# A change to a kernel

A Trainium2 kernel in Tile for eight cores. Each change is traced through the code before it is run; then its result is given, and at the end why.

## The inputs

From the reference program:

~~~python
D_MODEL = 1024
BATCH = 1
SEQ = 2048
DEPTH = 1
D_MIX = D_MODEL
D_MLSTM = D_MIX // 2
D_CONV = D_MIX - D_MLSTM
N_MLSTM_HEADS = 4
HEAD_DIM = D_MLSTM // N_MLSTM_HEADS
N_CONV_GROUPS = 4
CONV_GROUP_DIM = D_CONV // N_CONV_GROUPS
CONV_WIDTH = 31
QK_CONV_WIDTH = 4
CHUNK = 128
D_FF = 4 * D_MODEL
EPS = 1e-6
D_IN_PROJ = 4 * D_MLSTM + 2 * N_MLSTM_HEADS + 2 * D_CONV
kernel_name = "hybrid_mlstm_conformerconv_sqrelu_sandwich"
_drawn_inputs = setup_float32
def setup_float32(seed: int = 0) -> dict:
    key = jax.random.key(0)
    ks = jax.random.split(key, 20)
    f32 = jnp.float32
    def gain(k, shape):
        return (1.0 + 0.1 * jax.random.normal(k, shape)).astype(f32)
    def dense(k, shape, fan_in):
        return (jax.random.normal(k, shape) * fan_in ** -0.5).astype(f32)
    f_bias = jnp.linspace(3.0, 6.0, N_MLSTM_HEADS)[None, :] + 0.1 * jax.random.normal(ks[4], (DEPTH, N_MLSTM_HEADS))
    i_bias = 0.1 * jax.random.normal(ks[5], (DEPTH, N_MLSTM_HEADS))
    return {
        "x": jax.random.normal(ks[0], (BATCH, SEQ, D_MODEL), f32),
        "pre_mix_norm_w": gain(ks[1], (DEPTH, D_MODEL)),
        "w_in": dense(ks[2], (DEPTH, D_MODEL, D_IN_PROJ), D_MODEL),
        "qk_conv_w": dense(ks[3], (DEPTH, QK_CONV_WIDTH, 2 * D_MLSTM), QK_CONV_WIDTH),
        "qk_conv_b": (0.02 * jax.random.normal(ks[6], (DEPTH, 2 * D_MLSTM))).astype(f32),
        "gate_bias": jnp.concatenate([i_bias, f_bias], axis=-1).astype(f32),
        "mlstm_norm_w": gain(ks[7], (DEPTH, D_MLSTM)),
        "conv_w": dense(ks[8], (DEPTH, CONV_WIDTH, D_CONV), CONV_WIDTH),
        "conv_b": (0.02 * jax.random.normal(ks[9], (DEPTH, D_CONV))).astype(f32),
        "conv_norm_w": gain(ks[10], (DEPTH, D_CONV)),
        "conv_norm_b": (0.02 * jax.random.normal(ks[11], (DEPTH, D_CONV))).astype(f32),
        "w_out": dense(ks[12], (DEPTH, D_MIX, D_MODEL), D_MIX),
        "post_mix_norm_w": gain(ks[13], (DEPTH, D_MODEL)),
        "pre_mlp_norm_w": gain(ks[14], (DEPTH, D_MODEL)),
        "w_ff1": dense(ks[15], (DEPTH, D_MODEL, D_FF), D_MODEL),
        "w_ff2": dense(ks[16], (DEPTH, D_FF, D_MODEL), D_FF),
        "post_mlp_norm_w": gain(ks[17], (DEPTH, D_MODEL)),
    }
def setup_float32(seed=0):
    import zlib
    import numpy as np
    out = dict(_drawn_inputs(seed))
    spreads = {}
    factors = {'qk_conv_b': 4.72, 'conv_norm_b': 4.86}
    for name, (base, spread) in spreads.items():
        noise = np.random.default_rng([zlib.crc32(name.encode()), seed]).standard_normal(out[name].shape)
        drawn = base * np.exp(spread * noise) if base else spread * noise
        out[name] = __import__('jax').numpy.asarray(drawn.astype(out[name].dtype))
    for name, factor in factors.items():
        out[name] = (out[name] * factor).astype(out[name].dtype)
    return out
def setup_inputs():
    return {k: jnp.asarray(v).astype(jnp.bfloat16) for k, v in setup_float32(0).items()}
~~~

## The kernel

This version passes the check below. Parts that the changes do not touch are left out, as marked.

~~~python
import math
import numpy as np
import concourse.bass as bass
from concourse import mybir
from concourse.expressions import smax
from concourse.libnrt import PhysicalAddress
from concourse.replica_groups import get_dma_mask_from_physical, logical_to_physical_core_id
BF = mybir.dt.bfloat16
F32 = mybir.dt.float32
A = mybir.AluOpType
AF = mybir.ActivationFunctionType
ET = mybir.EngineType
EPS = 1e-6
GROUPS = [list(range(8))]
LNS = math.log(0.25 * 128.0 ** -0.5)
def input_shard_spec():
    return {}
def _bf16_table():
    t = np.zeros((128, 864), np.float32)
    t[:, 0:128] = np.eye(128)
    s = np.arange(128)
    t[:, 224:352] = np.where(s[:, None] > s[None, :], -1e30, 0.0)
    for h in range(4):
        for k in (h, 32 + h, 64 + h):
            t[k, 352 + 128 * h:352 + 128 * (h + 1)] = 1.0
    t[:, 128:192] = (s[:, None] % 64 == np.arange(64)[None, :])
    t[:, 192:224] = (s[:, None] % 32 == np.arange(32)[None, :])
    return t
def _rank_table():
    t = np.zeros((8, 128, 48), np.float32)
    for r in range(8):
        t[r, :, 0] = 1.0 if r > 0 else 0.0
        t[r, :, 8:16] = (np.arange(8) < r)[None, :]
        t[r, :, 16:24] = np.where(np.arange(8) < r, 0.0, -1e30)[None, :]
        for q in range(3):
            for h in range(4):
                t[r, 32 * q + h, 32 + 4 * q + h] = 1.0
        t[r, :, 24:28] = (np.arange(128)[:, None] == np.arange(4)[None, :])
    return t.reshape(8 * 128, 48)
def kernel(tc, ins, outs):
    nc = tc.nc
    out = outs[0]
    V, S, P, T = nc.vector, nc.scalar, nc.gpsimd, nc.tensor
# ... lines 44 to 46 left out
    w_in = ins["w_in"][0].rearrange("(k p) e -> p k e", p=128)
    w_out = ins["w_out"][0].rearrange("(k p) e -> p k e", p=128)
# ... lines 49 to 57 left out
    ):
        sb = tc.alloc_tile_pool(name="act1", bufs=1)
        def mm(name, shape=(128, 512)):
            return pmm.tile(list(shape), F32, tag="mm", name=name)
        warm = cst.tile([128, 8], F32, name="warm")
        V.memset(warm[:], 0.0)
        S.activation(warm[:, 0:1], warm[:, 1:2], AF.Softplus)
        wz = wk.tile([128, 512], BF, tag="jk", bufs=2, name="wz")
        V.memset(wz[:], 0.0)
        cw = cst.tile([32, 512], BF, name="cw")
        V.memset(cw[:], 0.0)
        halfc = cst.tile([128, 8], F32, name="halfc")
        V.memset(halfc[:], -0.5)
        pid = nc.sync.partition_id()
        xt = [sb.tile([128, 1024], BF, name=f"x{j}") for j in range(2)]
        xh = sb.tile([32, 1024], BF, name="xh")
# ... lines 74 to 76 left out
        rt = cst.tile([128, 48], F32, name="rt")
        nc.sync.dma_start(out=rt[:], in_=rt_d[bass.ds(pid * 128, 128), :])
        bi = cst.tile([128, 224], BF, name="bi")
        P.dma_start(out=bi[:], in_=bt_d[:, 0:224])
        ident, eye2, eye32 = bi[:, 0:128], bi[:, 128:192], bi[:, 192:224]
        def vec(nm):
            src = ins[nm][0]
            return src.rearrange("t (k p) -> (t k) p", p=128) if nm == "qk_conv_w" else src.rearrange("(k p) -> k p", p=128)
        vra = cst.tile([48, 128], BF, name="vra")
        vrb = cst.tile([24, 128], BF, name="vrb")
        for nm, o, n in (("pre_mix_norm_w", 0, 8), ("qk_conv_b", 8, 8), ("qk_conv_w", 16, 32)):
            P.dma_start(out=vra[o:o + n, :], in_=vec(nm))
        P.dma_start(out=cw[0:31, :], in_=ins["conv_w"][0])
        wg = cst.tile([128, 8, 8], BF, name="wg")
        nc.sync.dma_start(out=wg[:], in_=w_in[:, :, 2048:2056])
        def wload(src):
            t = wts.tile([128, 8, 512] if src.shape[1] == 8 else [128, 4, 1024], BF, tag="w", name="w")
            nc.sync.dma_start(out=t[:], in_=src)
            return t
        w_k = wload(w_in[:, :, 512:1024])
        gb = cst.tile([4, 2], BF, name="gb")
        nc.sync.dma_start(out=gb[:], in_=ins["gate_bias"][0].rearrange("(g h) -> h g", g=2))
        bt = cst.tile([128, 640], BF, name="bt")
        nc.sync.dma_start(out=bt[:], in_=bt_d[:, 224:864])
        maskneg = bt[:, 0:128]
        def sel(h):
            return bt[:, 128 + 128 * h:256 + 128 * h]
        w_v = wload(w_in[:, :, 1024:1536])
        for nm, o, n in (("mlstm_norm_w", 0, 4), ("conv_norm_w", 4, 4), ("conv_norm_b", 8, 4), ("pre_mlp_norm_w", 12, 8), ("conv_b", 20, 4)):
            nc.sync.dma_start(out=vrb[o:o + n, :], in_=vec(nm))
        w_q = wload(w_in[:, :, 0:512])
        w_ga = wload(w_in[:, :, 2568:3080])
        w_va = wload(w_in[:, :, 2056:2568])
        w_o = wload(w_in[:, :, 1536:2048])
        def pw_half(out_, in_, n=1):
            P.tensor_tensor(out_, in_, halfc[0:in_.shape[0], 0:n], A.pow)
        pwm = mm("pwm")
        for _ in range(10):
            T.matmul(pwm[:], wz[:, 0:128], wz[:], start=True, stop=True)
        hA = sb.tile([128, 5, 290], BF, name="hA")
        hB = sb.tile([128, 3, 290], BF, name="hB")
        def hT(k, a, b):
            return hA[:, k, a:b] if k < 5 else hB[:, k - 5, a:b]
        vt = cst.tile([128, 48], F32, name="vt")
        vt2 = cst.tile([128, 24], F32, name="vt2")
# ... lines 122 to 126 left out
        def pn_sq(i):
            t, p, _ = xs[i]
            ss = wk.tile([128, 2], F32, tag="ss", bufs=3, name="ss")
            jk = wk.tile([128, 512], BF, tag="jk", bufs=2, name="jk")
            jk2 = wk.tile([128, 512], BF, tag="jk2", bufs=1, name="jk2")
            S.activation(jk[0:p, :], t[:, 0:512], AF.Square, scale=1.0 / 32, accum_out=ss[0:p, 0:1])
            V.scalar_tensor_tensor(jk2[0:p, :], t[:, 512:1024], 1.0 / 1024, t[:, 512:1024], A.mult, A.mult, accum_out=ss[0:p, 1:2])
            ms = wk.tile([128, 2], F32, tag="ms", bufs=3, name="ms")
# ... lines 135 to 139 left out
        def pn_x(i):
            t, p, _ = xs[i]
            xq = wk.tile([128, 1024], BF, tag="xn", name="xq")
            V.tensor_scalar(xq[0:p, :], t[:], msq[i][0:p, 1:2], None, A.mult)
            xqs.append(xq)
        def pn_t(i):
            _, p, _ = xs[i]
            tp = ptp.tile([128, 5, 128], BF, tag="tp", name="tp")
            tq = pmm.tile([128, 3, 128], BF, tag="mm", name="tq")
            for k in range(8):
                dst = tp[:, k, 0:p] if k < 5 else tq[:, k - 5, 0:p]
                T.transpose(dst, xqs[i][0:p, 128 * k:128 * (k + 1)], bi[0:p, 0:p])
            tps.append((tp, tq))
        def pn_e(i):
            _, p, off = xs[i]
            for k in range(5, 8):
                S.activation(hB[:, k - 5, off:off + p], tps[i][1][:, k - 5, 0:p], AF.Copy, scale=pmw[:, k:k + 1])
            V.tensor_tensor(hA[:, :, off:off + p], tps[i][0][:, :, 0:p], pmw[:, 0:5].unsqueeze(2).to_broadcast([128, 5, p]), A.mult)
        pn_sq(0)
        pn_sq(1)
        pv = ptp.tile([128, 1024], BF, tag="tp", name="pv")
# ... lines 161 to 174 left out
        w2c = cst.tile([128, 16, 8], BF, name="w2c")
        S.activation(w2c[:], pw[:], AF.Copy, scale=0.5)
        WD = cst.tile([128, 16, 8, 32], BF, name="WD")
        def wd(g):
            P.tensor_tensor(WD[:, 4 * g:4 * g + 4].rearrange("p a b c -> p (a b) c"), eye32.unsqueeze(1).to_broadcast([128, 32, 32]),
                            w2c[:, 4 * g:4 * g + 4].rearrange("p a b -> p (a b)").unsqueeze(2).to_broadcast([128, 32, 32]), A.mult)
        I4 = rt[0:4, 24:28]
        S12 = rt[0:68, 32:44]
        gbf = cst.tile([4, 2], F32, name="gbf")
        gbn = cst.tile([4, 1], F32, name="gbn")
        zer = sb.tile([4, 256], F32, name="zer")
        P.memset(zer[:], 0.0)
        P.tensor_copy(gbf[:], gb[:])
        P.tensor_scalar(gbn[:], gbf[:, 1:2], -1.0, None, A.mult)
        pay = sb.tile([128, 4, 130], BF, name="pay")
        P.memset(pay[:], 0.0)
        R = sb.tile([128, 256], BF, name="R")
        P.memset(R[:], 0.0)
        va = sb.tile([128, 2, 4, 130], BF, name="va")
        P.memset(va[:, :, :, 128:130], 1.0)
        u = sb.tile([128, 4, 290], BF, name="u")
        P.memset(u[:, :, 288:290], 0.0)
        US = sb.tile([128, 16, 266], BF, name="US")
        ones4 = cst.tile([4, 128], F32, name="ones4")
        P.memset(ones4[:], 1.0)
        lns = cst.tile([128, 1], F32, name="lns")
        P.memset(lns[:], LNS)
        def row(name, n=256):
            return sb.tile([4, n], F32, name=name)
        pgi, pgf = mm("pgi", (4, 256)), mm("pgf", (4, 256))
        for c in range(2):
            for (pg, c0) in ((pgf, 4), (pgi, 0)):
# ... lines 207 to 211 left out
        stk = sb.tile([68, 256], F32, name="stk")
        P.memset(stk[:], 0.0)
        stk2 = sb.tile([68, 256], F32, name="stk2")
        P.memset(stk2[:], 0.0)
        aa, wrow = stk[0:4, :], stk[32:36, :]
        S.activation(sp[:], pgf[:], AF.Softplus, scale=-1.0, bias=gbn[:])
        V.tensor_tensor_scan(nb[:], sp[:], zer[:], 0.0, A.add, A.add)
        V.scalar_tensor_tensor(aa, pgi[:], gbf[:, 0:1], nb[:], A.add, A.add)
        V.tensor_tensor_scan(mm_[:], aa, aa, -1e30, A.max, A.max)
        sw = row("sw")
        V.tensor_scalar(sw[:], aa, mm_[:, 255:256], None, A.subtract)
        S.activation(wrow, sw[:], AF.Exp)
        gpay = sb.tile([4, 2], F32, name="gpay")
        P.tensor_tensor(gpay[:, 0:1], mm_[:, 255:256], nb[:, 255:256], A.subtract)
        P.tensor_scalar(gpay[:, 1:2], nb[:, 255:256], -1.0, None, A.mult)
        gev = sb.tile([4, 8, 2], F32, name="gev")
        every = sb.tile([128, 8, 520], BF, name="every")
        r1, r2 = row("r1"), row("r2")
        hi, mi = sb.tile([4, 256], BF, name="hi"), sb.tile([4, 256], BF, name="mi")
        P.tensor_scalar(hi[:], mm_[:], -1.0, None, A.mult)
        P.tensor_copy(R[0:4, :], hi[:])
        P.tensor_tensor(r1[:], mm_[:], hi[:], A.add)
        P.tensor_scalar(mi[:], r1[:], -1.0, None, A.mult)
        P.tensor_copy(R[32:36, :], mi[:])
        P.tensor_tensor(r2[:], r1[:], mi[:], A.add)
        P.tensor_scalar(R[64:68, :], r2[:], -1.0, None, A.mult)
        def qk_mm(w, h, ch):
            ps = mm("pqk")
            for k in range(8):
                T.matmul(ps[:, 0:259], w[:, k, 128 * h:128 * (h + 1)], hT(k, 29, 288), start=(k == 0), stop=(k == 7))
            z = wk.tile([128, 256], F32, tag="z", bufs=4, name="z")
            S.activation(z[:], ps[:, 0:256], AF.Identity, scale=qcw[:, ch:ch + 1], bias=qcb[:, ch:ch + 1])
            return ps, z
        def qk_tap(ps, z, ch, j):
            V.scalar_tensor_tensor(z[:], ps[:, j:j + 256], qcw[:, 8 * j + ch:8 * j + ch + 1], z[:], A.mult, A.add)
        def qk_act(z, dst):
            tq = wk.tile([128, 256], F32, tag="tq", name="tq")
            S.activation(tq[:], z[:], AF.Tanh, scale=0.5)
            V.scalar_tensor_tensor(dst, tq[:], 1.0, z[:], A.add, A.mult)
        def q_tile(h):
            ps, z = qk_mm(w_q, h, h)
            for j in range(1, 4):
                qk_tap(ps, z, h, j)
            qk_act(z, qT[:, h, :])
        kT = sb.tile([128, 4, 256], BF, name="kT")
        qT = sb.tile([128, 4, 256], BF, name="qT")
        for hp in range(2):
            pz = [qk_mm(w_k, 2 * hp + i, 4 + 2 * hp + i) for i in range(2)]
            for j in range(1, 4):
                for i in range(2):
                    qk_tap(*pz[i], 4 + 2 * hp + i, j)
            for i in range(2):
                qk_act(pz[i][1], kT[:, 2 * hp + i, :])
        wd(0)
        for c in range(2):
            ps = mm("pv_")
            for k in range(8):
                T.matmul(ps[:], hT(k, 32 + 128 * c, 160 + 128 * c), w_v[:, k, :], start=(k == 0), stop=(k == 7))
            S.copy(va[:, c, :, 0:128], ps[:].rearrange("p (h e) -> p h e", h=4))
        pc = mm("pc")
        for c in range(2):
            T.matmul(pc[:, 8 * c:8 * c + 8], stk[0:36, 128 * c:128 * c + 128], S12[0:36, 0:8], start=True, stop=True)
        pv2 = ptp.tile([128, 1024], BF, tag="tp", name="pv2")
        T.transpose(pv2[:, 0:24], vrb[:], bi[0:24, 0:24])
        acol = sb.tile([128, 2, 8], F32, name="acol")
        V.tensor_copy(acol[:].rearrange("p a b -> p (a b)"), pc[:, 0:16])
        S.copy(vt2[:], pv2[:, 0:24])
        def vg(g):
            pga, pva = mm("pga"), mm("pva")
            for (ps, w) in ((pga, w_ga), (pva, w_va)):
                for k in range(8):
                    T.matmul(ps[:, 0:288], w[:, k, 128 * g:128 * (g + 1)], hT(k, 0, 288), start=(k == 0), stop=(k == 7))
            th = wk.tile([128, 288], BF, tag="th", name="th")
            S.activation(th[:], pga[:, 0:288], AF.Tanh, scale=0.5)
            V.scalar_tensor_tensor(u[:, g, 0:288], th[:], 1.0, pva[:, 0:288], A.add, A.mult)
        uD = nc.dram_tensor("u_shift", [2, 256, 290], BF)
        def shift(g):
            d = uD[g // 2]
            nc.sync.dma_start(out=d.rearrange("(g p) t -> p g t", p=128), in_=u[:, g:g + 2, :])
            for s in range(4):
                nc.sync.dma_start(out=US[32 * s:32 * s + 32, 4 * g:4 * g + 8, :], in_=d.rearrange("(k p) t -> p k t", p=32)[:, :, 8 * s:8 * s + 266])
        EE = []
        for h in range(4):
            pe = mm("pe")
            T.matmul(pe[:, 0:256], sel(h), R[:, 0:256], start=True, stop=False)
            T.matmul(pe[:, 0:128], ident, maskneg, start=False, stop=True)
            T.matmul(pe[:, 256:384], sel(h), R[:, 128:256], start=True, stop=False)
            T.matmul(pe[:, 256:384], ident, maskneg, start=False, stop=True)
            E = sb.tile([128, 384], BF, name=f"E{h}")
            S.activation(E[:, 0:256], pe[:, 0:256], AF.Exp, bias=acol[:, 0, h:h + 1])
            S.activation(E[:, 256:384], pe[:, 256:384], AF.Exp, bias=acol[:, 1, h:h + 1])
            EE.append(E)
        vg(0)
        kw = sb.tile([128, 2, 4, 128], BF, name="kw")
        for c in range(2):
            tp = ptp.tile([128, 8, 128], BF, tag="tp", name="tpk")
            for h in range(4):
                T.transpose(tp[:, h, :], kT[:, h, 128 * c:128 * c + 128], ident)
            V.tensor_tensor(kw[:, c, :, :], tp[:, 0:4, :], acol[:, c, 4:8].unsqueeze(2).to_broadcast([128, 4, 128]), A.mult)
        q_tile(0)
        for hp in range(2):
            ps = mm("pst")
            for h2 in range(2):
                h = 2 * hp + h2
                for c in range(2):
                    T.matmul(ps[:, 129 * h2:129 * h2 + 129], kw[:, c, h, :], va[:, c, h, 0:129], start=(c == 0), stop=(c == 1))
            S.copy(pay[:, 2 * hp:2 * hp + 2, 0:129], ps[:, 0:258].rearrange("p (h e) -> p h e", h=2))
        with tc.collective(replica_groups=GROUPS, shared_outs=[gev[:], every[:]], sems=2) as cc:
            i0 = cc.remote_dma_broadcast_einops(gev[:], gpay[:], remote_sem=cc.sems[0], repeat="R p f -> S p R f")
            i1 = cc.remote_dma_broadcast_einops(every[:], pay[:].rearrange("p h e -> p (h e)"), remote_sem=cc.sems[1], repeat="R p f -> S p R f")
            cc.wait_inc(cc.sems[0], i0, acquire=[gev[:]])
            wd(1)
            cc.wait_inc(cc.sems[1], i1, acquire=[every[:]])
        wd(2)
        wd(3)
        vg(1)
        shift(0)
        pre, wl, suml, msk = (sb.tile([4, 8], F32, name=n) for n in ("pre", "wl", "suml", "msk"))
        Bv, Mv = gev[:, :, 1], gev[:, :, 0]
        z8 = cst.tile([4, 8], F32, name="z8")
        V.memset(z8[:], 0.0)
        V.tensor_tensor_scan(pre[:], Bv, z8[:], 0.0, A.add, A.add)
        V.tensor_tensor(msk[:], Bv, rt[0:4, 8:16], A.mult)
        pr = sb.tile([4, 2], F32, name="pr")
        V.tensor_reduce(pr[:, 0:1], msk[:], mybir.AxisListType.X, A.add)
        V.tensor_tensor(wl[:], Mv, pre[:], A.subtract)
        V.scalar_tensor_tensor(wl[:], wl[:], pr[:, 0:1], rt[0:4, 16:24], A.add, A.add)
        V.tensor_reduce(pr[:, 1:2], wl[:], mybir.AxisListType.X, A.max)
        V.tensor_tensor(pr[:, 1:2], pr[:, 1:2], pr[:, 0:1], A.max)
        wexp = sb.tile([4, 8], F32, name="wexp")
        V.tensor_scalar(suml[:], wl[:], pr[:, 1:2], None, A.subtract)
        S.activation(wexp[:], suml[:], AF.Exp)
        wdg = sb.tile([4, 8, 4], F32, name="wdg")
        V.tensor_tensor(wdg[:], wexp[:].unsqueeze(2).to_broadcast([4, 8, 4]), I4.unsqueeze(1).to_broadcast([4, 8, 4]), A.mult)
        q_tile(1)
        pwc = mm("pwc", (128, 32))
        T.matmul(pwc[:], ones4[:], wdg[:].rearrange("p a b -> p (a b)"), start=True, stop=True)
        wcol = sb.tile([128, 32], F32, name="wcol")
        V.tensor_copy(wcol[:], pwc[:])
        mt = row("mt")
        al, be, em = stk2[0:4, :], stk2[32:36, :], stk2[64:68, :]
        t1, t2, t3 = r1, r2, sw
        P.tensor_scalar(mt[:], mm_[:], pr[:, 1:2], None, A.max)
        P.tensor_tensor(t1[:], mm_[:], mt[:], A.subtract)
        P.tensor_scalar(t3[:], mt[:], pr[:, 1:2], None, A.subtract)
        P.tensor_tensor(t2[:], nb[:], mt[:], A.subtract)
        P.tensor_scalar(t2[:], t2[:], 80.0, None, A.min)
        vg(2)
        q_tile(2)
        for h in range(4):
            for r in range(7):
                o = i = every[:, r, 130 * h:130 * h + 130]
                wc = wcol[:, 4 * r + h:4 * r + h + 1]
                if h == 3 or (h == 1 and r % 2):
                    S.activation(o, i, AF.Copy, scale=wc)
                else:
                    V.tensor_scalar(o, i, wc, None, A.mult)
        vg(3)
        shift(2)
        q_tile(3)
        Cin = sb.tile([128, 4, 130], BF, name="Cin")
        for hp in range(2):
            pci = mm("pci")
            for r in range(7):
                T.matmul(pci[:, 0:260], ident, every[:, r, 260 * hp:260 * hp + 260], start=(r == 0), stop=(r == 6))
            V.tensor_copy(Cin[:, 2 * hp:2 * hp + 2, :].rearrange("p b e -> p (b e)"), pci[:, 0:260])
        S.activation(al, t1[:], AF.Exp, bias=lns[0:4, :])
        S.activation(be, t3[:], AF.Exp, scale=-1.0, bias=lns[0:4, :])
        S.activation(em, t2[:], AF.Exp)
        S.activation(warm[:, 2:3], warm[:, 1:2], AF.Silu)
        gate_t = cst.tile([1, 8], BF, name="gate_t")
        nc.sync.dma_start(out=gate_t[:], in_=every[0:1, 7, 0:8])
        w_ou = [wload(w_out[:, :, 512 * i:512 * (i + 1)]) for i in range(2)]
        xr = cst.tile([128, 4, 512], BF, name="xr")
        wpost = cst.tile([128, 512], BF, name="wpost")
        wpost2 = cst.tile([128, 512], BF, name="wpost2")
        for h in range(2):
            nc.sync.dma_start(out=xr[64 * h:64 * h + 64, :, :], in_=x[0, bass.ds(pid * 256, 256), 512 * h:512 * h + 512].rearrange("(t p) f -> p t f", p=64))
            nc.sync.dma_start(out=wpost[64 * h:64 * h + 64, :], in_=ins["post_mix_norm_w"][0:1, 512 * h:512 * h + 512].to_broadcast([64, 512]))
            nc.sync.dma_start(out=wpost2[64 * h:64 * h + 64, :], in_=ins["post_mlp_norm_w"][0:1, 512 * h:512 * h + 512].to_broadcast([64, 512]))
        w_1 = [wload(w1v[:, :, 512 * i:512 * (i + 1)]) for i in range(8)]
        w_2 = [wload(w2v[:, 4 * i:4 * i + 4, :]) for i in range(8)]
        EP = []
        for h in range(4):
            ps = mm("psc")
            T.matmul(ps[:, 0:256], kT[:, h, 0:128], qT[:, h, :], start=True, stop=True)
            T.matmul(ps[:, 256:384], kT[:, h, 128:256], qT[:, h, 128:256], start=True, stop=True)
            V.tensor_tensor(EE[h][:], ps[:, 0:384], EE[h][:], A.mult)
            EP.append(EE[h])
        pc2 = mm("pc2")
        for c in range(2):
            T.matmul(pc2[:, 12 * c:12 * c + 12], stk2[:, 128 * c:128 * c + 128], S12[:], start=True, stop=True)
        abe = sb.tile([128, 32], F32, name="abe")
        V.tensor_copy(abe[:, 0:24], pc2[:, 0:24])
        def abc(c, i, h=0, n=1):
            return abe[:, 12 * c + 4 * i + h:12 * c + 4 * i + h + n]
        tho = sb.tile([128, 2, 512], BF, name="tho")
        def ogate(c):
            ps = mm("po")
            for k in range(8):
                T.matmul(ps[:], hT(k, 32 + 128 * c, 160 + 128 * c), w_o[:, k, :], start=(k == 0), stop=(k == 7))
            S.activation(tho[:, c, :], ps[:], AF.Tanh, scale=0.5)
        cvb = sb.tile([128, 4, 256], BF, name="cvb")
        def dconv(g):
            ps = mm("pcv", (128, 256))
            for j in range(8):
                for b in range(4):
                    T.matmul(ps[32 * b:32 * b + 32, :], WD[:, 4 * g + b, j, :], US[:, 4 * g + b, 2 + j:258 + j], start=(j == 0), stop=(j == 7), tile_position=(0, 32 * b))
            S.activation(cvb[:, g, :], ps[:], AF.Identity, bias=cbv[:, g:g + 1])
        def cvtr(c, tp):
            for g in range(4):
                T.transpose(tp[:, 4 * c + g, :], cvb[:, g, 128 * c:128 * c + 128], ident)
        yT = cst.tile([128, 8, 256], BF, name="yT")
        def conv_stats(ps):
            st = wk.tile([128, 4, 6], F32, tag="cst_", name="st")
            mv = wk.tile([128, 4, 2], F32, tag="cmv_", name="mv")
            for g in range(4):
                V.bn_stats(st[:, g, :], ps[:, g, :])
            for g in range(4):
                V.bn_aggr(mv[:, g, :], st[:, g, :])
            rs = wk.tile([128, 12], F32, tag="rs", name="rs")
            V.tensor_scalar(rs[:, 0:4], mv[:, :, 1], EPS, None, A.add)
            pw_half(rs[:, 4:8], rs[:, 0:4], 4)
            return ps, mv, rs
        def conv_apply(ps, mv, rs):
            V.scalar_tensor_tensor(rs[:, 8:12], mv[:, :, 0], -1.0, rs[:, 4:8], A.mult, A.mult)
            zc = wk.tile([128, 512], BF, tag="zc", name="zc")
            for g in range(4):
                S.activation(zc[:, 128 * g:128 * g + 128], ps[:, g, :], AF.Identity, scale=rs[:, 4 + g:5 + g], bias=rs[:, 8 + g:9 + g])
            return zc
        def conv_out(c, zc):
            tp = ptp.tile([128, 8, 128], BF, tag="tp", name="tpc")
            for g in range(4):
                T.transpose(tp[:, g, :], zc[:, 128 * g:128 * g + 128], ident)
            for g in range(4):
                S.activation(yT[:, 4 + g, 128 * c:128 * c + 128], tp[:, g, :], AF.Silu, bias=cnb[:, g:g + 1], scale=cnw[:, g:g + 1])
        num = sb.tile([128, 2, 4, 130], F32, name="num")
        for h in range(4):
            pin, pit = mm("pin", (128, 2, 130)), mm("pit", (128, 2, 130))
            T.matmul(pit[:, 0, 0:129], EP[h][:, 0:128], va[:, 0, h, 0:129], start=True, stop=True)
            T.matmul(pit[:, 1, 0:129], EP[h][:, 128:256], va[:, 0, h, 0:129], start=True, stop=False)
            T.matmul(pit[:, 1, 0:129], EP[h][:, 256:384], va[:, 1, h, 0:129], start=False, stop=True)
            for c in range(2):
                T.matmul(pin[:, c, 0:129], qT[:, h, 128 * c:128 * c + 128], Cin[:, h, 0:129], start=True, stop=True)
            for c in range(2):
                tmp = wk.tile([128, 130], F32, tag="tmp", bufs=4, name="tmp")
                S.activation(tmp[:, 0:129], pin[:, c, 0:129], AF.Copy, scale=abc(c, 1, h))
                V.scalar_tensor_tensor(num[:, c, h, 0:129], pit[:, c, 0:129], abc(c, 0, h), tmp[:, 0:129], A.mult, A.add)
        def head_stats(c):
            st = wk.tile([128, 4, 6], F32, tag="cst_", name="st2")
            mv = wk.tile([128, 4, 2], F32, tag="cmv_", name="mv2")
            for h in range(4):
                V.bn_stats(st[:, h, :], num[:, c, h, 0:128])
            dn = wk.tile([128, 4], F32, tag="dn", name="dn")
            V.scalar_tensor_tensor(dn[:], num[:, c, :, 128], -1.0, num[:, c, :, 128], A.mult, A.max)
            for h in range(4):
                V.bn_aggr(mv[:, h, :], st[:, h, :])
            V.tensor_tensor(dn[:], dn[:], abc(c, 2, 0, 4), A.max)
            V.reciprocal(dn[:], dn[:])
            v2 = wk.tile([128, 16], F32, tag="vr2", name="v2")
            V.tensor_tensor(v2[:, 0:4], dn[:], dn[:], A.mult)
            V.tensor_tensor(v2[:, 0:4], v2[:, 0:4], mv[:, :, 1], A.mult)
            V.tensor_scalar(v2[:, 0:4], v2[:, 0:4], EPS, None, A.add)
            pw_half(v2[:, 4:8], v2[:, 0:4], 4)
            return mv, dn, v2
        def head_apply(c, mv, dn, v2):
            V.tensor_tensor(v2[:, 8:12], v2[:, 4:8], dn[:], A.mult)
            V.scalar_tensor_tensor(v2[:, 12:16], mv[:, :, 0], -1.0, v2[:, 8:12], A.mult, A.mult)
            hn = wk.tile([128, 512], BF, tag="hn", name="hn")
            for h in range(4):
                if h % 2:
                    V.tensor_scalar(hn[:, 128 * h:128 * h + 128], num[:, c, h, 0:128], v2[:, 8 + h:9 + h], v2[:, 12 + h:13 + h], A.mult, A.add)
                else:
                    S.activation(hn[:, 128 * h:128 * h + 128], num[:, c, h, 0:128], AF.Identity, scale=v2[:, 8 + h:9 + h], bias=v2[:, 12 + h:13 + h])
            return hn
        def head_gate(c, hn):
            ym = wk.tile([128, 512], BF, tag="ym", bufs=1, name="ym")
            V.scalar_tensor_tensor(ym[:], tho[:, c, :], 1.0, hn[:], A.add, A.mult)
            return ym
        def head_out(c, ym):
            tp = ptp.tile([128, 8, 128], BF, tag="tp", name="tpy")
            for h in range(4):
                T.transpose(tp[:, h, :], ym[:, 128 * h:128 * h + 128], ident)
            V.scalar_tensor_tensor(yT[:, 0:4, 128 * c:128 * c + 128], tp[:, 0:4, :], 0.5, mlw.unsqueeze(2).to_broadcast([128, 4, 128]), A.mult, A.mult)
        x1 = [cst.tile([128, 512], BF, name=f"x1_{t}") for t in range(4)]
        h2T = cst.tile([128, 8, 256], BF, name="h2T")
        pairm = cst.tile([128, 2, 64], F32, name="pairm")
        P.tensor_copy(pairm[:], eye2.unsqueeze(1).to_broadcast([128, 2, 64]))
        ssx = cst.tile([128, 4], F32, name="ssx")
        def pair_sum(ss, n=1):
            pp = ptp.tile([128, 512], F32, tag="tp", name="pp")
            T.matmul(pp[:, 0:n], pairm[:].rearrange("p a b -> p (a b)"), ss, start=True, stop=True)
            return pp[:, 0:n]
        def wout_mm(t, ps, ks):
            for k in ks:
                for i in range(2):
                    T.matmul(ps[64 * i:64 * i + 64, :], yT[:, k, 64 * t:64 * t + 64], w_ou[i][:, k, :], start=(k == 0), stop=(k == 7), tile_position=(0, 64 * i))
        def post_a(ps):
            ss = wk.tile([128, 1], F32, tag="ssp", bufs=3, name="ssp")
            jk = wk.tile([128, 512], BF, tag="jk", bufs=2, name="jkp")
            S.activation(jk[:], ps[:], AF.Square, scale=1.0 / 32, accum_out=ss[:])
            return ss
        def wout_post(t, ps, ss):
            pp = pair_sum(ss[:])
            ms = wk.tile([128, 2], F32, tag="ms", bufs=3, name="msp")
            V.tensor_scalar(ms[:, 0:1], pp, EPS, None, A.add)
            pw_half(ms[:, 1:2], ms[:, 0:1])
            tt = wk.tile([128, 512], BF, tag="tt", name="tt")
            V.scalar_tensor_tensor(tt[:], ps[:], ms[:, 1:2], wpost[:], A.mult, A.mult)
            V.tensor_tensor(x1[t][:], tt[:], xr[:, t, :], A.add)
            jk = wk.tile([128, 512], BF, tag="jk", bufs=2, name="jkx")
            S.activation(jk[:], x1[t][:], AF.Square, scale=1.0 / 32, accum_out=ssx[:, t:t + 1])
        def wout_tr(t):
            tp = ptp.tile([128, 4, 2, 64], BF, tag="tp", name="tp2")
            for k in range(4):
                T.transpose(tp[:, k].rearrange("p a b -> p (a b)"), x1[t][:, 128 * k:128 * (k + 1)], ident)
            V.tensor_tensor(h2T[:, :, 64 * t:64 * t + 64].rearrange("p (h k) t -> p h k t", h=2), tp[:].rearrange("p k h t -> p h k t"),
                            pmlp.rearrange("p (h k) -> p h k", h=2).unsqueeze(3).to_broadcast([128, 2, 4, 64]), A.mult)
        ogate(0)
        hs0 = head_stats(0)
        hs1 = head_stats(1)
        for g in range(4):
            dconv(g)
        hn0 = head_apply(0, *hs0)
        ym0 = head_gate(0, hn0)
        ptv = ptp.tile([128, 8, 128], BF, tag="tp", name="ptv")
        cvtr(0, ptv)
        cvtr(1, ptv)
        ptv0, ptv1 = ptv[:, 0:4, :], ptv[:, 4:8, :]
        cs0 = conv_stats(ptv0)
        head_out(0, ym0)
        ogate(1)
        zc0 = conv_apply(*cs0)
        hn1 = head_apply(1, *hs1)
        cs1 = conv_stats(ptv1)
        po = [mm("pwo") for _ in range(2)]
        so = [None] * 4
        wout_mm(0, po[0], range(4))
        conv_out(0, zc0)
        wout_mm(1, po[1], range(4))
        ym1 = head_gate(1, hn1)
        zc1 = conv_apply(*cs1)
        head_out(1, ym1)
        wout_mm(0, po[0], range(4, 8))
        so[0] = post_a(po[0])
        wout_mm(1, po[1], range(4, 8))
        so[1] = post_a(po[1])
        conv_out(1, zc1)
        po += [mm("pwo") for _ in range(2)]
        wout_mm(2, po[2], range(4))
        wout_post(0, po[0], so[0])
        wout_mm(3, po[3], range(4))
        wout_post(1, po[1], so[1])
        wout_mm(2, po[2], range(4, 8))
        so[2] = post_a(po[2])
        wout_mm(3, po[3], range(4, 8))
        so[3] = post_a(po[3])
        wout_tr(0)
        wout_post(2, po[2], so[2])
        wout_tr(1)
        sb.release()
        sb = tc.alloc_tile_pool(name="act2", bufs=1, reuse_waits="tile")
        a2T = sb.tile([128, 32, 256], BF, name="a2T")
        def ff1(f, c0, n):
            ps = mm("pf")
            for k in range(8):
                T.matmul(ps[:, 0:n], w_1[f // 4][:, k, 128 * (f % 4):128 * (f % 4) + 128], h2T[:, k, c0:c0 + n], start=(k == 0), stop=(k == 7))
            rl = wk.tile([128, 256], BF, tag="rl", bufs=3, name="rl")
            S.activation(rl[:, 0:n], ps[:, 0:n], AF.Relu)
            V.tensor_tensor(a2T[:, f, c0:c0 + n], rl[:, 0:n], rl[:, 0:n], A.mult)
# ... lines 582 to 591 left out
        r2 = cst.tile([128, 4], F32, name="r2sq")
        r4 = cst.tile([128, 4], F32, name="r4")
# ... lines 594 to 600 left out
        land = sb.tile([128, 4, 8, 512], BF, name="land")
        fins = [sb.tile([128, 512], BF, name=f"fin{t}") for t in range(4)]
        def ff2_mm(t, ps, fs):
            for f in fs:
                for i in range(2):
                    T.matmul(ps[64 * i:64 * i + 64, :], a2T[:, f, 64 * t:64 * t + 64], w_2[f // 4][:, f % 4, 512 * i:512 * i + 512], start=(f == 0), stop=(f == 31), tile_position=(0, 64 * i))
        def ff2_post(t, ps, ss):
            pp = pair_sum(ss[:])
            q = wk.tile([128, 8], F32, tag="nq", name="nq")
# ... lines 610 to 618 left out
            tt = wk.tile([128, 512], BF, tag="tt", name="tt2")
# ... lines 620 to 631 left out
        with tc.collective(replica_groups=GROUPS, shared_outs=[land[:]], sems=4) as cc:
            for arm in tc.SwitchCoreId([ET.Pool], n=128):
# ... lines 634 to 641 left out
                else:
                    cc.wait_entry_barrier(synchronizes=[land[:]])
                    tot = 0
                    for rr in range(1, 8):
                        p2 = logical_to_physical_core_id(base + rr, arm.node_id_4, trn_type="TRN2")
                        tot += bin(get_dma_mask_from_physical(p2, pd)).count("1")
                    for t in range(4):
                        for h in range(2):
                            P.dma_start(out=ov[h, t, :, 0, :], in_=fins[t][64 * h:64 * h + 64, :])
                        cc.wait_inc(cc.sems[t], tot, acquire=[land[:, t]])
                        for h in range(2):
                            P.dma_start(out=ov[h, t, :, 1:8, :], in_=land[64 * h:64 * h + 64, t, 1:8, :])
        sb.release()
def _np_bf16(a):
    import ml_dtypes
    return a.astype(ml_dtypes.bfloat16)
~~~

## The check

Each version is built for the chip and then run in the instruction-level simulator with its race detector on. The run must end, and the outputs must be finite and agree with the reference within bounds. A version can fail by a data race, a semaphore race, a deadlock, NaN or inf, wrong values, a read of memory that it has not written, or a refusal by the build. The simulator fills memory that was never written with NaN and refuses most reads of bytes that still belong to an earlier tile. Tile gives a tile its slot at its first write; tiles of one tag take their slots in the order in which the code first writes them, while other ready work may be reordered; a deadlock over slots is found when the kernel is built.

## Change 1, to the kernel above

~~~diff
--- before.py
+++ after.py
@@ -12,7 +12,7 @@
 ET = mybir.EngineType
 EPS = 1e-6
 GROUPS = [list(range(8))]
-LNS = math.log(0.25 * 128.0 ** -0.5)
+LNS = -0.5 * math.log(128.0)
 def input_shard_spec():
     return {}
 def _bf16_table():
@@ -106,8 +106,6 @@
             nc.sync.dma_start(out=vrb[o:o + n, :], in_=vec(nm))
         w_q = wload(w_in[:, :, 0:512])
         w_ga = wload(w_in[:, :, 2568:3080])
-        w_va = wload(w_in[:, :, 2056:2568])
-        w_o = wload(w_in[:, :, 1536:2048])
         def pw_half(out_, in_, n=1):
             P.tensor_tensor(out_, in_, halfc[0:in_.shape[0], 0:n], A.pow)
         pwm = mm("pwm")
@@ -197,6 +195,8 @@
         US = sb.tile([128, 16, 266], BF, name="US")
         ones4 = cst.tile([4, 128], F32, name="ones4")
         P.memset(ones4[:], 1.0)
+        ecs = cst.tile([4, 8], F32, name="ecs")
+        P.memset(ecs[:], math.e)
         lns = cst.tile([128, 1], F32, name="lns")
         P.memset(lns[:], LNS)
         def row(name, n=256):
@@ -220,12 +220,14 @@
         V.tensor_tensor_scan(mm_[:], aa, aa, -1e30, A.max, A.max)
         sw = row("sw")
         V.tensor_scalar(sw[:], aa, mm_[:, 255:256], None, A.subtract)
-        S.activation(wrow, sw[:], AF.Exp)
         gpay = sb.tile([4, 2], F32, name="gpay")
         P.tensor_tensor(gpay[:, 0:1], mm_[:, 255:256], nb[:, 255:256], A.subtract)
         P.tensor_scalar(gpay[:, 1:2], nb[:, 255:256], -1.0, None, A.mult)
         gev = sb.tile([4, 8, 2], F32, name="gev")
         every = sb.tile([128, 8, 520], BF, name="every")
+        cc_cm = tc.collective(replica_groups=GROUPS, shared_outs=[gev[:], every[:]], sems=2)
+        cc = cc_cm.__enter__()
+        i0 = cc.remote_dma_broadcast_einops(gev[:], gpay[:], remote_sem=cc.sems[0], repeat="R p f -> S p R f")
         r1, r2 = row("r1"), row("r2")
         hi, mi = sb.tile([4, 256], BF, name="hi"), sb.tile([4, 256], BF, name="mi")
         P.tensor_scalar(hi[:], mm_[:], -1.0, None, A.mult)
@@ -235,6 +237,11 @@
         P.tensor_copy(R[32:36, :], mi[:])
         P.tensor_tensor(r2[:], r1[:], mi[:], A.add)
         P.tensor_scalar(R[64:68, :], r2[:], -1.0, None, A.mult)
+        gate_1 = cst.tile([1, 8], BF, name="gate_1")
+        nc.sync.dma_start(out=gate_1[:], in_=hi[0:1, 0:8])
+        w_va = wload(w_in[:, :, 2056:2568])
+        w_o = wload(w_in[:, :, 1536:2048])
+        cc.wait_inc(cc.sems[0], i0, acquire=[gev[:]])
         def qk_mm(w, h, ch):
             ps = mm("pqk")
             for k in range(8):
@@ -244,29 +251,30 @@
             return ps, z
         def qk_tap(ps, z, ch, j):
             V.scalar_tensor_tensor(z[:], ps[:, j:j + 256], qcw[:, 8 * j + ch:8 * j + ch + 1], z[:], A.mult, A.add)
-        def qk_act(z, dst):
-            tq = wk.tile([128, 256], F32, tag="tq", name="tq")
-            S.activation(tq[:], z[:], AF.Tanh, scale=0.5)
-            V.scalar_tensor_tensor(dst, tq[:], 1.0, z[:], A.add, A.mult)
         def q_tile(h):
             ps, z = qk_mm(w_q, h, h)
             for j in range(1, 4):
                 qk_tap(ps, z, h, j)
-            qk_act(z, qT[:, h, :])
+            S.activation(qT[:, h, :], z[:], AF.Silu)
         kT = sb.tile([128, 4, 256], BF, name="kT")
         qT = sb.tile([128, 4, 256], BF, name="qT")
+        zk = []
         for hp in range(2):
             pz = [qk_mm(w_k, 2 * hp + i, 4 + 2 * hp + i) for i in range(2)]
+            if hp == 0:
+                S.activation(wrow, sw[:], AF.Exp)
             for j in range(1, 4):
                 for i in range(2):
                     qk_tap(*pz[i], 4 + 2 * hp + i, j)
-            for i in range(2):
-                qk_act(pz[i][1], kT[:, 2 * hp + i, :])
+            zk += pz
         wd(0)
         for c in range(2):
             ps = mm("pv_")
             for k in range(8):
                 T.matmul(ps[:], hT(k, 32 + 128 * c, 160 + 128 * c), w_v[:, k, :], start=(k == 0), stop=(k == 7))
+            if c == 0:
+                for h in range(4):
+                    S.activation(kT[:, h, :], zk[h][1][:], AF.Silu)
             S.copy(va[:, c, :, 0:128], ps[:].rearrange("p (h e) -> p h e", h=4))
         pc = mm("pc")
         for c in range(2):
@@ -290,42 +298,12 @@
             nc.sync.dma_start(out=d.rearrange("(g p) t -> p g t", p=128), in_=u[:, g:g + 2, :])
             for s in range(4):
                 nc.sync.dma_start(out=US[32 * s:32 * s + 32, 4 * g:4 * g + 8, :], in_=d.rearrange("(k p) t -> p k t", p=32)[:, :, 8 * s:8 * s + 266])
-        EE = []
-        for h in range(4):
-            pe = mm("pe")
-            T.matmul(pe[:, 0:256], sel(h), R[:, 0:256], start=True, stop=False)
-            T.matmul(pe[:, 0:128], ident, maskneg, start=False, stop=True)
-            T.matmul(pe[:, 256:384], sel(h), R[:, 128:256], start=True, stop=False)
-            T.matmul(pe[:, 256:384], ident, maskneg, start=False, stop=True)
-            E = sb.tile([128, 384], BF, name=f"E{h}")
-            S.activation(E[:, 0:256], pe[:, 0:256], AF.Exp, bias=acol[:, 0, h:h + 1])
-            S.activation(E[:, 256:384], pe[:, 256:384], AF.Exp, bias=acol[:, 1, h:h + 1])
-            EE.append(E)
-        vg(0)
         kw = sb.tile([128, 2, 4, 128], BF, name="kw")
         for c in range(2):
             tp = ptp.tile([128, 8, 128], BF, tag="tp", name="tpk")
             for h in range(4):
                 T.transpose(tp[:, h, :], kT[:, h, 128 * c:128 * c + 128], ident)
             V.tensor_tensor(kw[:, c, :, :], tp[:, 0:4, :], acol[:, c, 4:8].unsqueeze(2).to_broadcast([128, 4, 128]), A.mult)
-        q_tile(0)
-        for hp in range(2):
-            ps = mm("pst")
-            for h2 in range(2):
-                h = 2 * hp + h2
-                for c in range(2):
-                    T.matmul(ps[:, 129 * h2:129 * h2 + 129], kw[:, c, h, :], va[:, c, h, 0:129], start=(c == 0), stop=(c == 1))
-            S.copy(pay[:, 2 * hp:2 * hp + 2, 0:129], ps[:, 0:258].rearrange("p (h e) -> p h e", h=2))
-        with tc.collective(replica_groups=GROUPS, shared_outs=[gev[:], every[:]], sems=2) as cc:
-            i0 = cc.remote_dma_broadcast_einops(gev[:], gpay[:], remote_sem=cc.sems[0], repeat="R p f -> S p R f")
-            i1 = cc.remote_dma_broadcast_einops(every[:], pay[:].rearrange("p h e -> p (h e)"), remote_sem=cc.sems[1], repeat="R p f -> S p R f")
-            cc.wait_inc(cc.sems[0], i0, acquire=[gev[:]])
-            wd(1)
-            cc.wait_inc(cc.sems[1], i1, acquire=[every[:]])
-        wd(2)
-        wd(3)
-        vg(1)
-        shift(0)
         pre, wl, suml, msk = (sb.tile([4, 8], F32, name=n) for n in ("pre", "wl", "suml", "msk"))
         Bv, Mv = gev[:, :, 1], gev[:, :, 0]
         z8 = cst.tile([4, 8], F32, name="z8")
@@ -340,14 +318,24 @@
         V.tensor_tensor(pr[:, 1:2], pr[:, 1:2], pr[:, 0:1], A.max)
         wexp = sb.tile([4, 8], F32, name="wexp")
         V.tensor_scalar(suml[:], wl[:], pr[:, 1:2], None, A.subtract)
-        S.activation(wexp[:], suml[:], AF.Exp)
+        P.tensor_tensor(wexp[:], ecs[:], suml[:], A.pow)
         wdg = sb.tile([4, 8, 4], F32, name="wdg")
-        V.tensor_tensor(wdg[:], wexp[:].unsqueeze(2).to_broadcast([4, 8, 4]), I4.unsqueeze(1).to_broadcast([4, 8, 4]), A.mult)
+        P.tensor_tensor(wdg[:], wexp[:].unsqueeze(2).to_broadcast([4, 8, 4]), I4.unsqueeze(1).to_broadcast([4, 8, 4]), A.mult)
+        q_tile(0)
+        for hp in range(2):
+            ps = mm("pst")
+            for h2 in range(2):
+                h = 2 * hp + h2
+                for c in range(2):
+                    T.matmul(ps[:, 129 * h2:129 * h2 + 129], kw[:, c, h, :], va[:, c, h, 0:129], start=(c == 0), stop=(c == 1))
+            S.copy(pay[:, 2 * hp:2 * hp + 2, 0:129], ps[:, 0:258].rearrange("p (h e) -> p h e", h=2))
+        i1 = cc.remote_dma_broadcast_einops(every[:], pay[:].rearrange("p h e -> p (h e)"), remote_sem=cc.sems[1], repeat="R p f -> S p R f")
         q_tile(1)
+        q_tile(2)
         pwc = mm("pwc", (128, 32))
         T.matmul(pwc[:], ones4[:], wdg[:].rearrange("p a b -> p (a b)"), start=True, stop=True)
         wcol = sb.tile([128, 32], F32, name="wcol")
-        V.tensor_copy(wcol[:], pwc[:])
+        S.copy(wcol[:], pwc[:])
         mt = row("mt")
         al, be, em = stk2[0:4, :], stk2[32:36, :], stk2[64:68, :]
         t1, t2, t3 = r1, r2, sw
@@ -356,32 +344,44 @@
         P.tensor_scalar(t3[:], mt[:], pr[:, 1:2], None, A.subtract)
         P.tensor_tensor(t2[:], nb[:], mt[:], A.subtract)
         P.tensor_scalar(t2[:], t2[:], 80.0, None, A.min)
-        vg(2)
-        q_tile(2)
+        dgt = wts.tile([128, 8, 512], BF, tag="w", name="dgt")
+        dg = dgt[:].rearrange("p a (b c) -> p (a b) c", c=128)
+        def diag(h):
+            P.tensor_tensor(dg[:, 7 * h:7 * h + 7, :], ident.unsqueeze(1).to_broadcast([128, 7, 128]),
+                            wcol[:].rearrange("p (r h) -> p r h", h=4)[:, 0:7, h].unsqueeze(2).to_broadcast([128, 7, 128]), A.mult)
+        q_tile(3)
+        diag(0)
+        diag(1)
+        cc.wait_inc(cc.sems[1], i1, acquire=[every[:]])
+        cc_cm.__exit__(None, None, None)
+        diag(2)
+        diag(3)
+        for g in range(1, 4):
+            wd(g)
+        vg(0)
+        vg(1)
+        gate_t = cst.tile([1, 8], BF, name="gate_t")
+        nc.sync.dma_start(out=gate_t[:], in_=every[0:1, 7, 0:8])
+        w_ou = [wload(w_out[:, :, 0:512])]
+        shift(0)
+        w_ou.append(wload(w_out[:, :, 512:1024]))
+        EE = []
         for h in range(4):
-            for r in range(7):
-                o = i = every[:, r, 130 * h:130 * h + 130]
-                wc = wcol[:, 4 * r + h:4 * r + h + 1]
-                if h == 3 or (h == 1 and r % 2):
-                    S.activation(o, i, AF.Copy, scale=wc)
-                else:
-                    V.tensor_scalar(o, i, wc, None, A.mult)
-        vg(3)
-        shift(2)
-        q_tile(3)
-        Cin = sb.tile([128, 4, 130], BF, name="Cin")
-        for hp in range(2):
-            pci = mm("pci")
-            for r in range(7):
-                T.matmul(pci[:, 0:260], ident, every[:, r, 260 * hp:260 * hp + 260], start=(r == 0), stop=(r == 6))
-            V.tensor_copy(Cin[:, 2 * hp:2 * hp + 2, :].rearrange("p b e -> p (b e)"), pci[:, 0:260])
+            pe = mm("pe")
+            T.matmul(pe[:, 0:256], sel(h), R[:, 0:256], start=True, stop=False)
+            T.matmul(pe[:, 0:128], ident, maskneg, start=False, stop=True)
+            T.matmul(pe[:, 256:384], sel(h), R[:, 128:256], start=True, stop=False)
+            T.matmul(pe[:, 256:384], ident, maskneg, start=False, stop=True)
+            E = sb.tile([128, 384], BF, name=f"E{h}")
+            S.activation(E[:, 0:256], pe[:, 0:256], AF.Exp, bias=acol[:, 0, h:h + 1])
+            S.activation(E[:, 256:384], pe[:, 256:384], AF.Exp, bias=acol[:, 1, h:h + 1])
+            EE.append(E)
         S.activation(al, t1[:], AF.Exp, bias=lns[0:4, :])
         S.activation(be, t3[:], AF.Exp, scale=-1.0, bias=lns[0:4, :])
         S.activation(em, t2[:], AF.Exp)
-        S.activation(warm[:, 2:3], warm[:, 1:2], AF.Silu)
-        gate_t = cst.tile([1, 8], BF, name="gate_t")
-        nc.sync.dma_start(out=gate_t[:], in_=every[0:1, 7, 0:8])
-        w_ou = [wload(w_out[:, :, 512 * i:512 * (i + 1)]) for i in range(2)]
+        vg(2)
+        vg(3)
+        shift(2)
         xr = cst.tile([128, 4, 512], BF, name="xr")
         wpost = cst.tile([128, 512], BF, name="wpost")
         wpost2 = cst.tile([128, 512], BF, name="wpost2")
@@ -398,6 +398,13 @@
             T.matmul(ps[:, 256:384], kT[:, h, 128:256], qT[:, h, 128:256], start=True, stop=True)
             V.tensor_tensor(EE[h][:], ps[:, 0:384], EE[h][:], A.mult)
             EP.append(EE[h])
+        Cin = sb.tile([128, 4, 130], BF, name="Cin")
+        for hp in range(2):
+            pci = mm("pci")
+            for h in (2 * hp, 2 * hp + 1):
+                for r in range(7):
+                    T.matmul(pci[:, 130 * (h - 2 * hp):130 * (h - 2 * hp) + 130], dg[:, 7 * h + r, :], every[:, r, 130 * h:130 * h + 130], start=(r == 0), stop=(r == 6))
+            V.tensor_copy(Cin[:, 2 * hp:2 * hp + 2, :].rearrange("p b e -> p (b e)"), pci[:, 0:260])
         pc2 = mm("pc2")
         for c in range(2):
             T.matmul(pc2[:, 12 * c:12 * c + 12], stk2[:, 128 * c:128 * c + 128], S12[:], start=True, stop=True)
@@ -406,9 +413,11 @@
         def abc(c, i, h=0, n=1):
             return abe[:, 12 * c + 4 * i + h:12 * c + 4 * i + h + n]
         tho = sb.tile([128, 2, 512], BF, name="tho")
-        def ogate(c):
+        def ogate(c, hook=None):
             ps = mm("po")
             for k in range(8):
+                if hook:
+                    hook(k)
                 T.matmul(ps[:], hT(k, 32 + 128 * c, 160 + 128 * c), w_o[:, k, :], start=(k == 0), stop=(k == 7))
             S.activation(tho[:, c, :], ps[:], AF.Tanh, scale=0.5)
         cvb = sb.tile([128, 4, 256], BF, name="cvb")
@@ -458,8 +467,8 @@
                 S.activation(tmp[:, 0:129], pin[:, c, 0:129], AF.Copy, scale=abc(c, 1, h))
                 V.scalar_tensor_tensor(num[:, c, h, 0:129], pit[:, c, 0:129], abc(c, 0, h), tmp[:, 0:129], A.mult, A.add)
         def head_stats(c):
-            st = wk.tile([128, 4, 6], F32, tag="cst_", name="st2")
-            mv = wk.tile([128, 4, 2], F32, tag="cmv_", name="mv2")
+            st = wk.tile([128, 4, 6], F32, tag="cst2", name="st2")
+            mv = wk.tile([128, 4, 2], F32, tag="cmv2", name="mv2")
             for h in range(4):
                 V.bn_stats(st[:, h, :], num[:, c, h, 0:128])
             dn = wk.tile([128, 4], F32, tag="dn", name="dn")
@@ -527,33 +536,36 @@
                 T.transpose(tp[:, k].rearrange("p a b -> p (a b)"), x1[t][:, 128 * k:128 * (k + 1)], ident)
             V.tensor_tensor(h2T[:, :, 64 * t:64 * t + 64].rearrange("p (h k) t -> p h k t", h=2), tp[:].rearrange("p k h t -> p h k t"),
                             pmlp.rearrange("p (h k) -> p h k", h=2).unsqueeze(3).to_broadcast([128, 2, 4, 64]), A.mult)
-        ogate(0)
+        S.activation(warm[:, 2:3], warm[:, 1:2], AF.Silu)
         hs0 = head_stats(0)
         hs1 = head_stats(1)
         for g in range(4):
             dconv(g)
+        ptv = ptp.tile([128, 8, 128], BF, tag="tp", name="ptv")
+        ptv0, ptv1 = ptv[:, 0:4, :], ptv[:, 4:8, :]
+        def mid_o(k):
+            if k == 2:
+                cvtr(0, ptv)
+                cvtr(1, ptv)
         hn0 = head_apply(0, *hs0)
+        ogate(0, mid_o)
+        cs0 = conv_stats(ptv0)
         ym0 = head_gate(0, hn0)
-        ptv = ptp.tile([128, 8, 128], BF, tag="tp", name="ptv")
-        cvtr(0, ptv)
-        cvtr(1, ptv)
-        ptv0, ptv1 = ptv[:, 0:4, :], ptv[:, 4:8, :]
-        cs0 = conv_stats(ptv0)
+        cs1 = conv_stats(ptv1)
+        hn1 = head_apply(1, *hs1)
+        zc0 = conv_apply(*cs0)
+        ogate(1)
         head_out(0, ym0)
-        ogate(1)
-        zc0 = conv_apply(*cs0)
-        hn1 = head_apply(1, *hs1)
-        cs1 = conv_stats(ptv1)
         po = [mm("pwo") for _ in range(2)]
         so = [None] * 4
         wout_mm(0, po[0], range(4))
         conv_out(0, zc0)
-        wout_mm(1, po[1], range(4))
         ym1 = head_gate(1, hn1)
         zc1 = conv_apply(*cs1)
-        head_out(1, ym1)
+        wout_mm(1, po[1], range(4))
         wout_mm(0, po[0], range(4, 8))
         so[0] = post_a(po[0])
+        head_out(1, ym1)
         wout_mm(1, po[1], range(4, 8))
         so[1] = post_a(po[1])
         conv_out(1, zc1)
~~~

### Trace

1. The hunks, in order.
 - `LNS` loses its factor 0.25.
 - The loads of `w_va` and `w_o` (tag "w") move down behind a new `gate_1` DMA.
 - `ecs` [4,8] F32 is added and set to e on Pool.
 - The first collective is entered by hand. `i0` goes out early, and `wrow` moves.
 - The wait on `sems[0]` follows the R stores.
 - `qk_act` goes; `AF.Silu` writes `qT` and `kT`. Four `z` tiles stay live in `zk`.
 - EE, `vg(0)`, the `pay` block and the old collective move.
 - `wexp` becomes a Pool pow, `wdg` goes to Pool, and `wcol` is copied by ScalarE.
 - `dgt` takes a "w" slot, and `diag(h)` fills it. `i1` and its wait are split around other work.
 - `Cin` multiplies by diagonals instead of scaling `every` in place.
 - `ogate` gets a hook; `head_stats` gets the tags `cst2` and `cmv2`.
 - The tail is reordered.

2. Scale. The old `qk_act` gave (tanh(z/2)+1)·z = 2·silu(z), for q and for k. Products q·k were therefore four times the true ones, and `LNS` carried 0.25 into `al` and `be`. The new q and k are silu(z), and `LNS` = -0.5·ln 128. `al` multiplies EP·va (q·k) and `be` multiplies q·Cin, where Cin carries k; each loses 4 and regains 4. Column 128, the denominator, passes through the same products. `em` has no `LNS` and keeps its meaning. The values agree.

3. The `z` slots, bufs=4. `zk` holds four: z0 and z1 from hp=0, z2 and z3 from hp=1. `zk[h]` has h = 2·hp+i, and the Silu writes `kT[:, h, :]` after the taps, in the c == 0 trip. Is a fifth `z` wanted earlier? The next is `q_tile(0)`, after `kw`; it takes z0's slot when kT[0] is done. No cycle arises. `kT` is allocated before the loop and written before the `tpk` transposes.

4. `wrow` is written in the hp=0 trip. Its reader is `pc`, whose matmul over `stk[0:36]` comes later. Rows 4 to 31 come from the memset. `sw` is reused as `t3`, written by Pool much later; Tile tracks that write after read. This is ordered.

5. Does the early collective wait on itself across cores? On each core `i0` needs `gpay`, from the scans. Then come R, `wait_inc(cc.sems[0], i0, acquire=[gev[:]])`, `wd(0)`, `wexp`, `wdg`, `i1`, `diag(0)`, `diag(1)` and the wait on `sems[1]`. Every core sends `i0` before its first `wait_inc`. `i1` needs `pay`, which needs `kw`, `va`, `acol` and the PE; none needs Pool work placed after `i1`. The two semaphores stay separate, one per transfer, so an increment of `i1` cannot meet the wait for `i0`. `gpay` and `pay` are not rewritten after sending. `gev` is first read by V below its acquire, and `every` by the `gate_t` DMA and the PE below its own. The context is exited after both waits.

6. The SP queue. `gate_1` reads `hi[0:1, 0:8]`, 16 bytes into a [1,8] BF tile; `hi` is written by Pool before. `w_va` and `w_o` wait only behind this. `hi` does not depend on those weights, so no loop. Later: `gate_t`, w_ou[0], `shift(0)`, w_ou[1], `shift(2)`, xr, w_1.

7. Tag "w": does `dgt` create a slot cycle? The bufs count is in left-out lines. The order of first writes is w_k, w_v, w_q, w_ga, w_va, w_o, dgt, w_ou. With 6 slots dgt takes w_k's, free after the k matmuls. w_ou[0] takes w_v's and w_ou[1] w_q's, free after `q_tile(3)`. w_1[0] takes w_ga's, free after `vg(3)`; w_1[2] takes dgt's, free after Cin; w_1[3] takes w_o's, free after `ogate(1)`. With 4 slots dgt takes w_q's, free after `q_tile(3)`, which precedes `diag(0)`; w_ou[0] takes w_ga's, and `vg(3)` does not need `shift(0)`, which queues behind that load. With more slots it only gets easier. xr and wpost precede w_1, so no early consumer is stuck behind a late slot.

8. `diag`. `dgt` [128,8,512] viewed as 32 blocks of 128; h=0 writes blocks 0–6, h=1 7–13, h=3 21–27. Cin reads `7*h+r`, with r up to 6, so at most 27: all written, and blocks 28–31 are never read. `wcol` index 4r+h matches the flattening of `wdg` [4,8,4]. All operands are in SBUF, as Pool needs. Mixing BF and F32 inputs occurs already in `P.tensor_tensor(r1[:], mm_[:], hi[:], A.add)`. `pwc` in PSUM is read by ScalarE, which the Trainium skill allows in its PSUM access table.

9. `wexp`. Is the pow safe for masked ranks? On rank 0, pr[:,0]=0, every `wl` is about -1e30, and the max with pr[:,0] gives 0, so `suml` is about -1e30 and e to that power is 0, finite. On rank 7, r=7 is masked and the largest of the others gives an exponent of at most 0. `pw_half` shows in0 is the base and in1 the exponent, so ecs^suml has the right order.

10. Cin's PSUM. In `pci` columns 0:130 accumulate for r=0..6, then columns 130:260 open with start. The Trainium skill's PSUM page says a first matmul clears the bits of the whole bank, not its data; the first group is already complete, so its sums stand. 260 F32 is 1040 bytes, within a bank. `every` column 129 is zero through the memset of `pay`. Weights are rounded to BF where scaled products were rounded before: an error of like size.

11. The hook. At k=2 of `ogate(0)`, eight transposes into `ptv` come between accumulating matmuls into `po`. `ptv` is 8·128·2 = 2048 bytes, its own bank; `po` is another pool's bank. Transposes clear bits only in their own bank, so `po`'s sum survives. `cvb` is written by the dconv activations beforehand.

12. Tail tags. cs0 and cs1 now live together in `rs`, `cst_` and `cmv_`. Does the default count cover two? In the old order hs0 and hs1 both lived in `dn`, `vr2` and `cmv_` before either apply, so at least 2 slots exist. Head stats now have own tags of 96 and 32 bytes per slot, and the old `tq` slots of 1024 bytes are gone. `ym` bufs=1: `head_out(0)` precedes `head_gate(1)`. `hn0` and `hn1` are two live tiles.

13. Tag "tp": ptv, tpy0, tpc0, tpy1, tpc1, as before. With two slots tpc0 needs ptv's, freed by zc1, which is coded after `conv_out(0)` both before and now. By its data zc1 needs only cs1 and a second `zc` slot, so perhaps it is ready work that can run while tpc0 is blocked, if nothing holds it behind `conv_out(0)` on ScalarE.

14. yT order. t=0 and t=1 read columns 0:128, from `head_out(0)` and `conv_out(0)`, both coded before those matmul parts. t=2 and t=3 read 128:256 after `head_out(1)` and `conv_out(1)`.

15. No step met a fault. The riskiest access is the early use of `gev` and `every` inside a context held open over other engines' work; the separate semaphores and the line `cc.wait_inc(cc.sems[1], i1, acquire=[every[:]])` before the exit close it. The remaining doubt is the unseen pool counts. The forecast is a pass.

Verdict before the run: it passes the check (chance of passing: 77 in 100).

### Result

The version passed the check.

## Why change 1 passed

A near version deadlocked:

~~~text
concourse.bass_interp.DeadlockException: Deadlock detected!
Tile mv_1141 (needed by I-1146, InstBNStatsAggregate from kernel.py::440) is waiting for a slot of tag 'cmv_' of pool 'wk' (bufs=2); all of that tag's slots are held by mv2_945, mv_1126.
Tile w_790 (needed by I-791, InstDMACopy from kernel.py::94) is waiting for a slot of tag 'w' (without tag= or offset=, a tile's tag is its name) of pool 'wts' (bufs=10); all of that tag's slots are held by w_674, w_681, w_774, w_776, w_778, w_780, w_782, w_784, w_786, w_788.
If the tiles on a line above must be live at the same time, raise bufs= for their tag or give some of them another tag.
[cut]
~~~

From that version to this one:

~~~diff
--- before.py
+++ after.py
@@ -468,6 +468,6 @@
                 V.scalar_tensor_tensor(num[:, c, h, 0:129], pit[:, c, 0:129], abc(c, 0, h), tmp[:, 0:129], A.mult, A.add)
         def head_stats(c):
-            st = wk.tile([128, 4, 6], F32, tag="cst_", name="st2")
-            mv = wk.tile([128, 4, 2], F32, tag="cmv_", name="mv2")
+            st = wk.tile([128, 4, 6], F32, tag="cst2", name="st2")
+            mv = wk.tile([128, 4, 2], F32, tag="cmv2", name="mv2")
             for h in range(4):
                 V.bn_stats(st[:, h, :], num[:, c, h, 0:128])
~~~

The easiest place to break was the statistics tags. The changed tail codes `cs0 = conv_stats(ptv0)` and `cs1 = conv_stats(ptv1)` before `hn1 = head_apply(1, *hs1)` and `zc0 = conv_apply(*cs0)`. When cs1's `mv` is first written, hs1's `mv2` and cs0's `mv` both still have readers to come: three live tiles.

With one tag `cmv_` for all, the near version has, by its message, `bufs=2`, both slots "held by mv2_945, mv_1126": by the code's order hs1's tile and cs0's. `mv_1141`, cs1's, can get no slot, since the reads that would free one are coded after the blocked `V.bn_aggr`. That these reads stay behind it on VectorE is likely; the message names the waiting instruction and the two holders, not what keeps the holders' reads back. The line on `w_790` (tag `w`, bufs=10) is likely a consequence: by count it is w_2[0], behind two w_ou and eight w_1 tiles.

`tag="cst2"` and `tag="cmv2"` give the head statistics their own slots, so each tag holds two tiles for two users. The old kernel was safe with the shared tag because `hn1 = head_apply(1, *hs1)` came before `cs1`.

The rule, from the message and the code: at each first write, a tag must have one slot for the new tile and one for every earlier tile of that tag whose readers still to come stay behind that write; here that is three, against two.

On a chip. No chip run of this version is shown, and a pass in the simulator leaves that open.

The trace in hindsight. Step 12 decided it: it saw that "cs0 and cs1 now live together" and that the head statistics have own tags, and it derived at least two slots from the old order; the message prints bufs=2 for `cmv_`. It did not spell out the three-tile overlap that the shared tag would have met. The 10 slots that the message prints for tag "w" settle the doubt of step 7, which tried 6 and 4.

Step 13 rested on an unseen count of the "tp" pool and on the guess that zc1 "can run while tpc0 is blocked"; the pass settles that no deadlock arises there, not why. Its claim that with two slots tpc0 needs ptv's is false: tpy0's last reader, in `head_out(0, ym0)`, is coded before `conv_out(0, zc0)`, so tpy0's slot can be free for tpc0 without zc1. Step 12 also overcounts, without harm: cs0's `st` (tag `cst_`) is last read inside its own `conv_stats` call, and hn0 is last read by `ym0 = head_gate(0, hn0)`, before hn1 is written, so neither pair has to be live together.

To carry over. When a reorder moves one user's first write ahead of another's last read, count the live tiles of each shared tag at that write against its bufs; splitting the tag, as here, restores the slots.
